# Two layers of linear and differential attention, seven-product feed-forward, and gated embeddings

A Trainium2 kernel in Tile, and a series of changes to it. Each change is traced through the code, then its result is given.

The kernel runs two layers over 1024 tokens of width 1024: gated linear attention in layer 0, differential attention in layer 1, each followed by a feed-forward block and a gated embedding addition. Most fp32 operands are split, many of them by hi_lo, into a high and a low float32r part, and mm3 adds three TensorE products of those parts in PSUM. The feed-forward replaces each 2 × 2 block product by seven products, whose operand sums are formed on VectorE and GpSimd, and it passes its hidden blocks through a_dram to the output products. SBUF tiles come from tagged pools such as pw ("w", 6 slots), ph ("h", 8 slots) and praw ("raw", 4 slots). manual_schedule keeps the code order on TensorE, VectorE, ScalarE and GpSimd, while Tile derives the waits from reads, writes and slots.

## The inputs

The reference program's inputs, by name, type and shape:

~~~text
x: float32 [1, 1024, 1024]
p: float32 [2, 1, 1024, 256]
norm_mix: float32 [2, 1024]
norm_ffn: float32 [2, 1024]
ffn_w_in: float32 [2, 1024, 5632]
ffn_w_out: float32 [2, 2816, 1024]
ple_norm: float32 [2, 1024]
ple_w_gate: float32 [2, 1024, 1024]
ple_w_proj: float32 [2, 256, 1024]
gla_w_in: float32 [1, 1024, 3104]
gla_w_gate_f: float32 [1, 16, 512]
gla_b_gate_f: float32 [1, 512]
gla_w_gate_b: float32 [1, 16, 512]
gla_b_gate_b: float32 [1, 512]
gla_g_out: float32 [1, 256]
gla_w_out: float32 [1, 1024, 1024]
diff_w_in: float32 [1, 1024, 3072]
diff_g_q: float32 [1, 2, 64]
diff_g_k: float32 [1, 2, 64]
diff_lam_q1: float32 [1, 64]
diff_lam_k1: float32 [1, 64]
diff_lam_q2: float32 [1, 64]
diff_lam_k2: float32 [1, 64]
diff_g_sub: float32 [1, 128]
diff_w_out: float32 [1, 1024, 1024]
ssd_w_in: float32 [0, 1024, 6208]
ssd_conv_w: float32 [0, 5, 4096]
ssd_conv_b: float32 [0, 4096]
ssd_dt_bias_f: float32 [0, 32]
ssd_a_log_f: float32 [0, 32]
ssd_dt_bias_b: float32 [0, 32]
ssd_a_log_b: float32 [0, 32]
ssd_d: float32 [0, 32]
ssd_g_norm: float32 [0, 2048]
ssd_w_out: float32 [0, 2048, 1024]
dil_w_in: float32 [0, 1024, 9216]
dil_g_q: float32 [0, 3, 64]
dil_g_k: float32 [0, 3, 64]
dil_w_out: float32 [0, 1024, 1024]
~~~

## The kernel

This version passes the check below. Parts that the changes do not touch are left out, as marked.

~~~python
import itertools
import math
from contextlib import ExitStack
import concourse.bass as bass
import concourse.tile as tile
from concourse import mybir
from concourse._compat import with_exitstack
F32 = mybir.dt.float32
F32R = mybir.dt.float32r
U32 = mybir.dt.uint32
AF = mybir.ActivationFunctionType
ALU = mybir.AluOpType
AX = mybir.AxisListType
PSUM = bass.MemoryType.PSUM
DRAM = bass.MemoryType.DRAM
P = 128
S = 1024
D = 1024
KT = D // P
NT = S // P
DFF = 2816
NJ = DFF // P
NG = NJ // 2
EPS = 1e-6
GH = 4
GDV = 256
CH = 64
NC = S // CH
TAU = 16.0
Q_SCALE = 128 ** -0.5
PACE, PACE_END = 0.67, 0.72
DH = 8
LAMBDA_INIT = 0.8 - 0.6 * math.exp(-0.3)
ATT_SCALE = 64 ** -0.5
ALL = slice(None)
START = """
LX6 GL LX7 SQ6 wvL0 wvL1 SQ7 MU6 LX5 LX3 MU7 wvV0 LX4 zL wgL wvS1 TR6 TR7 SQ5 SQ4 wqL VM7 MU5 LX2 SQ3 zS MU4 TR5 LX1 wgS
# ... lines 38 to 41 left out
def f32(ap):
    return ap.bitcast(F32)
def sl(i, n=P):
    return slice(i * n, (i + 1) * n)
def both(pair, *idx):
    return pair[0][idx], pair[1][idx]
# ... lines 48 to 58 left out
):
# ... lines 60 to 62 left out
    const = ctx.enter_context(tc.tile_pool(name="const", bufs=1))
    praw = ctx.enter_context(tc.tile_pool(name="praw", bufs=4))
    pw = ctx.enter_context(tc.tile_pool(name="pw", bufs=6))
    ph = ctx.enter_context(tc.tile_pool(name="ph", bufs=8))
    tiny = ctx.enter_context(tc.tile_pool(name="tiny", bufs=4))
    psA = ctx.enter_context(tc.tile_pool(name="psA", bufs=2, space=PSUM))
    psB = ctx.enter_context(tc.tile_pool(name="psB", bufs=4, space=PSUM))
    dram = ctx.enter_context(tc.tile_pool(name="dram", bufs=1, space=DRAM))
    mhalf = const.tile([P, 8], F32, name="mhalf")
    bg = const.tile([P, 2, GH], F32, name="bg")
    rs = const.tile([P, GH, NT], F32, name="rs")
    ls = const.tile([P, 2], F32, name="ls")
    neglam = const.tile([P, 1], F32, name="neglam")
    const.tile([P, 24], F32, name="pad0")
    tiny.tile([P, 8], F32, tag="pad", name="pad1")
    ident = const.tile([P, P], F32, name="ident")
    nc.sync.dma_start(ident, c_ident)
    identr = const.tile([P, P], F32R, name="identr")
    nc.vector.tensor_copy(identr, ident)
    nc.vector.memset(mhalf, -0.5)
    def ptA(name):
        return psA.tile([P, 2, 512], F32, tag="A", name=name)
    def ptB(name):
        return psB.tile([P, 512], F32, tag="B", name=name)
    def ht(name, shape=None):
        return ph.tile([P] + (shape or [D]), F32, tag="h", name=name)
    def rawt(name, shape=None):
        return praw.tile([P] + (shape or [D]), F32, tag="raw", name=name)
    def open_pool(name, side="left"):
        return tc.alloc_tile_pool(name=name, bufs=1, side=side, reuse_waits="tile")
    def hi_lo(src, hi, lo, lo_eng=None):
        nc.scalar.copy(hi, src)
        (lo_eng or nc.vector).tensor_tensor(lo, src, f32(hi), ALU.subtract)
    def load_w(src, shape, name, pair=None, lo_eng=None):
        raw = rawt(name + "_raw", shape)
        nc.sync.dma_start(raw, src)
        pair = pair or tuple(pw.tile([P] + shape, F32R, tag="w", name=f"{name}{i}") for i in range(2))
        hi_lo(raw, pair[0], pair[1], lo_eng or nc.gpsimd)
        return pair
    def w_cols(w, k0, nk, c0, ncol):
        return w[k0 * P:(k0 + nk) * P, c0:c0 + ncol].rearrange("(k p) f -> p k f", p=P)
    def load_cols(w, k0, nk, c0, ncol, name):
        return load_w(w_cols(w, k0, nk, c0, ncol), [nk, ncol], name)
    def block_t(pool, name, bufs=2):
        return pool.tile([P, 4, D], F32R, tag="x", name=name, bufs=bufs)
# ... lines 108 to 119 left out
    def mm3(ps, lhs, rhs, start, stop, **kw):
        (lh, ll), (rh, rl) = lhs, rhs
        nc.tensor.matmul(ps, lh, rl, start=start, stop=False, **kw)
        nc.tensor.matmul(ps, ll, rh, start=False, stop=False, **kw)
        nc.tensor.matmul(ps, lh, rh, start=False, stop=stop, **kw)
    def rstd_of(ss, n, scale, name):
        r = tiny.tile([P, n], F32, tag=f"rstd{n}", name=name)
# ... lines 127 to 129 left out
    def load_g(row, name):
        g = const.tile([P, D], F32, tag="grow", name=name)
        nc.sync.dma_start(g, row.partition_broadcast(P))
        return g
# ... lines 134 to 139 left out
    def norm_sq(h, name):
        xn = rawt(name + "_xn")
        ss = tiny.tile([P, 1], F32, tag="ss", name=name + "_ss")
        nc.scalar.activation(xn, h, AF.Square, accum_out=ss)
        return xn, rstd_of(ss, 1, 1.0 / D, name + "_r")
    def norm_mul(xn, r, h, g):
        nc.vector.scalar_tensor_tensor(xn, h, r, g, ALU.mult, ALU.mult)
    def norm_t(h, g, hilo, name):
        xn, r = norm_sq(h, name)
        norm_mul(xn, r, h, g)
        transpose_t(xn, hilo[0], hilo[1], name)
    def half_tiles(pool, half, name, bufs=2):
        return tuple(pool.tile([P, KT, 512], F32R, tag="x", name=f"{name}{half}{i}", bufs=bufs) for i in range(2))
    def hx_t(hx, t):
        return both(hx[t // 4], ALL, ALL, sl(t % 4))
    def hx_kt(hx, k, t):
        return both(hx[t // 4], ALL, k, sl(t % 4))
    def hx_k(hx, k, half):
        return both(hx[half], ALL, k)
    pp_dram = [dram.tile([S, D], F32, name=f"pp_dram{i}") for i in range(2)]
    def load_p(layer, i, raw):
        nc.sync.dma_start(raw, p[layer, 0][:, sl(i, 256)].rearrange("(k p) t -> p k t", p=P))
# ... lines 162 to 166 left out
    def dump(i, h):
        if dbg is not None:
            for t in range(NT):
                nc.sync.dma_start(dbg[i, sl(t), :], h[t])
    def gla(hx, hx_pool, gain):
# ... lines 172 to 174 left out
        scores = pool.tile([P, NT, P], F32, name="scores")
        ob = pool.tile([P, NT, GDV], F32, name="ob")
        wg = pool.tile([P, 2, 512], F32R, name="wg")
# ... lines 178 to 186 left out
        def split_gates():
            raw = gcon.pop("raw")
            nc.scalar.copy(wg, raw)
            nc.vector.tensor_tensor(wg[64:96], raw[64:96], f32(wg[64:96]), ALU.subtract)
        def load_consts():
            c = const.tile([P, D], F32, tag="grow", name="gc")
# ... lines 193 to 198 left out
        o_dram = dram.tile([S, D], F32, name="o_dram")
        r_dram = dram.tile([S, D], F32, name="r_dram")
        zT = pool.tile([P, S], F32R, name="zT")
        class W:
            def __init__(self, c0, ncol, name, pool=pw, tag="w", src=w_in, kt=KT):
                self.c0, self.ncol, self.name, self.pool, self.tag, self.src, self.kt = c0, ncol, name, pool, tag, src, kt
                self.nk = min(KT, 1024 // ncol)
# ... lines 206 to 210 left out
            def split(self, i, eng=nc.gpsimd):
                raw = self.raw.pop(i)
                pools = [(self.pool, self.tag), (self.pool, self.tag) if self.kt == KT else (ph, "h")]
                pair = tuple(z.tile([P, self.nk, self.ncol], F32R, tag=tag, name=f"{self.name}_{i}{j}")
# ... lines 215 to 220 left out
            def parts(self):
                return range(self.kt // self.nk)
            def at(self, k):
                return both(self.pair[k // self.nk], ALL, k % self.nk)
        def trans_proj(w, dst, key, nm):
            t = ht(nm + "T", [2, 512])
            dst[key] = t.rearrange("p a b -> p (a b)")
# ... lines 228 to 247 left out
        def ple_proj(w, nm):
            raw, done = {}, None
            def evac(t, ps):
                for n in range(2):
                    r = pool.tile([P, 512], F32, tag="r", name=f"{nm}o{t}{n}", bufs=2)
                    nc.scalar.copy(r, ps[:, n, :])
                    nc.sync.dma_start(pp_dram[0][sl(t), sl(n, 512)], r)
            def load(i):
                if i < NT // 2:
                    raw[i] = pool.tile([P, 2, 256], F32, tag="v", name=f"{nm}p{i}", bufs=7)
                    load_p(0, i, raw[i])
            def split(t):
                pair = pool.tile([P, 2, 2, P], F32R, tag="v", name=f"{nm}h{t}", bufs=7)
# ... lines 261 to 281 left out
        def v_out(h):
            def emit(t, ps):
                v = pool.tile([P, 2, GDV], F32, tag="v", name=f"v{h}_{t}", bufs=7)
# ... lines 285 to 287 left out
        def r_out(h):
            def emit(t, ps):
                r = pool.tile([P, 2, GDV], F32, tag="r", name=f"r{h}_{t}", bufs=2)
# ... lines 291 to 335 left out
        def gm(h, d, half):
            st["gp", h, d, half] = ps = ptB(f"gps{h}{d}{half}")
            nc.tensor.matmul(ps, wg[:, d, sl(h)], zT[:, sl(half, 512)], start=True, stop=True)
        def ga(h, d, half):
            st["gt", h, d, half] = tmp = rawt(f"gt{h}{d}{half}", [2, 512])
            nc.scalar.activation(tmp[:, 0, :], st["gp", h, d, half], AF.Abs, bias=bg[:, d, h:h + 1])
        def gn(h, d, half):
            nc.vector.tensor_scalar(st["gt", h, d, half][:, 1, :], st.pop(("gp", h, d, half)), bg[:, d, h:h + 1], 0.0,
                                    ALU.add, ALU.min)
        def gx(h, d, half):
            tmp = st["gt", h, d, half]
            nc.scalar.activation(tmp[:, 0, :], tmp[:, 0, :], AF.Exp, scale=-1.0)
        def gl(h, d):
            for half in range(2):
                tmp = st["gt", h, d, half]
                nc.scalar.activation(tmp[:, 0, :], tmp[:, 0, :], AF.Ln, bias=1.0)
        def gs(h, d, half, eng=nc.gpsimd):
            tmp = st["gt", h, d, half]
            eng.tensor_tensor(tmp[:, 1, :], tmp[:, 1, :], tmp[:, 0, :], ALU.subtract)
        def gc(h, d, half):
            if (h, d) not in gate:
                gate[h, d] = (ht(f"B{h}_{d}"), pool.tile([P, 4, NT], F32, tag="mid", name=f"mid{h}_{d}", bufs=4))
# ... lines 358 to 370 left out
        def gal(h, d):
            m = gate[h, d][1]
            nc.scalar.activation(m[:, 2, :], m[:, 2, :], AF.Exp, scale=1.0 / TAU)
        def e(x, i):
            h, d, t = x
            B, m = gate[h, d]
            if i == 0:
                st["ex", x] = pool.tile([P, 2, P], F32, tag="ex", name="ex%d_%d_%d" % x, bufs=2)
            nc.scalar.activation(st["ex", x][:, i, :], B[:, sl(t)], AF.Exp, scale=(1 - 2 * i) / TAU, bias=m[:, 1 - i, t:t + 1])
        def q(x):
            h, d, t = x
            ex = st["ex", x][:, 0, :]
            nc.vector.scalar_tensor_tensor(ex, qT[h][:, sl(t)], Q_SCALE, ex, ALU.mult, ALU.mult)
        def k(x):
            h, d, t = x
            ex = st["ex", x][:, 1, :]
            nc.vector.tensor_tensor(ex, kT[h][:, sl(t)], ex, ALU.mult)
        def pair_t(x, tag, shape, bufs):
            st[tag, x] = tuple(pool.tile([P] + shape, F32R, tag=f"{tag}{i}", name="%s%d%d_%d_%d" % ((tag, i) + x), bufs=bufs)
                               for i in range(2))
        def hi(x):
            pair_t(x, "qk", [2, P], 3)
            nc.scalar.copy(st["qk", x][0], st["ex", x])
        def lo(x):
            qk = st["qk", x]
            nc.vector.tensor_tensor(qk[1], st["ex", x], f32(qk[0]), ALU.subtract)
        def kup(x):
            st["kp", x] = ps = ptB("kups%d_%d_%d" % x)[:, :P]
            nc.tensor.transpose(ps, st["ex", x][:, 1, :], ident)
        def kuh(x):
            pair_t(x, "ku", [P], 2)
            nc.scalar.copy(st["ku", x][0], st["kp", x])
        def kul(x):
            ku = st["ku", x]
            nc.vector.tensor_tensor(ku[1], st.pop(("kp", x)), f32(ku[0]), ALU.subtract)
        def vvh(x):
            pair_t(x, "vv", [GDV], 2)
            nc.scalar.copy(st["vv", x][0], vt[x[0], x[2]])
        def vvl(x):
            vv = st["vv", x]
            nc.vector.tensor_tensor(vv[1], vt[x[0], x[2]], f32(vv[0]), ALU.subtract)
        def sp(x):
            qk = st["qk", x]
            st["sp", x] = ps = ptB("sps%d_%d_%d" % x)[:, :P]
            mm3(ps, both(qk, ALL, 1), both(qk, ALL, 0), True, True)
        def sev(x):
            if x[1] == 1:
                nc.vector.tensor_copy(scores[:, x[2], :], st.pop(("sp", x)))
        def cp(x):
            if x[1] == 0:
                nc.vector.copy_predicated(scores[:, x[2], :], gcon["mf"].bitcast(U32), st.pop(("sp", x)))
        def ph_(x):
            if x[1] == 0:
                pair_t(x, "p", [P], 2)
                nc.scalar.copy(st["p", x][0], scores[:, x[2], :])
        def pl(x):
            if x[1] == 0:
                p_ = st["p", x]
                nc.vector.tensor_tensor(p_[1], scores[:, x[2], :], f32(p_[0]), ALU.subtract)
        def is_first(x):
            return x[2] == (NT - 1 if x[1] else 0)
        def is_last(x):
            return x[2] == (0 if x[1] else NT - 1)
        def prev(x):
            return (x[0], x[1], x[2] + 2 * x[1] - 1)
        def alpha(x):
            return gate[x[0], x[1]][1][:, 2, x[2]:x[2] + 1]
# ... lines 438 to 441 left out
        def w(x):
            if is_last(x):
                return
            st["w", x] = w_ = pool.tile([P, GDV], F32, tag="wst", name="wst%d_%d_%d" % x, bufs=2)
# ... lines 446 to 468 left out
        def oev(x):
            if x[1] == 1 and not is_first(x):
                nc.scalar.copy(ob[:, x[2], :], st.pop(("o", x)))
        def oad(x):
            h, d, t = x
            if d == 0:
                st["oo", x] = o = pool.tile([P, GDV], F32, tag="o", name="o%d_%d_%d" % x, bufs=2)
# ... lines 476 to 499 left out
        def load_z():
            wz["raw"] = raw = rawt("wz_raw", [KT, 32])
            nc.sync.dma_start(raw, w_cols(w_in, 0, KT, 3072, 32))
        def split_z():
            wz["pair"] = pair = tuple(pw.tile([P, KT, P], F32R, tag="w", name=f"wz{i}") for i in range(2))
# ... lines 505 to 515 left out
        def LX(t):
            xs[t] = ht(f"x{t}")
            nc.sync.dma_start(xs[t], x[sl(t), :])
        def GL():
            xs["g"] = load_g(gain, "gm0")
        def SQ(t):
            ss = tiny.tile([P, 1], F32, tag="ss", name=f"nx{t}ss")
            nc.scalar.activation(ptA(f"nx{t}sq").rearrange("p a b -> p (a b)"), xs[t], AF.Square, accum_out=ss)
            rst[t] = rstd_of(ss, 1, 1.0 / D, f"nx{t}r")
        def MU(t):
            nc.vector.scalar_tensor_tensor(xs[t], xs[t], rst.pop(t), xs["g"], ALU.mult, ALU.mult)
        def TR(t):
            transpose_t(xs.pop(t), *hx_t(hx, t), f"nx{t}")
# ... lines 529 to 629 left out
        E = mybir.EngineType
# ... lines 631 to 639 left out
    def out_tiles(hs, h_dram, wo, load, comp, nm):
        src, pair = {}, {}
        for i in range(NT + 2):
# ... lines 643 to 646 left out
            if i < NT:
                hs.append(ht(f"{nm}h{i}"))
                nc.sync.dma_start(hs[i], h_dram[sl(i), :])
            if 1 <= i <= NT:
                pair[i - 1] = tuple(pw.tile([P, KT, P], F32R, tag="w", name=f"{nm}t{i}{j}") for j in range(2))
                transpose_t(src.pop(i - 1), pair[i - 1][0], pair[i - 1][1], f"{nm}t{i - 1}")
            if i < NT:
                src[i] = comp(i)
            if i >= 2:
                t = i - 2
                if (t, -1) in mid:
                    mid[t, -1]()
                for n in range(2):
                    ps = ptA(f"{nm}{t}{n}")[:, 0, :]
                    for k in range(KT):
                        mm3(ps, both(pair[t], ALL, k), both(wo[k], ALL, sl(n, 512)), k == 0, k == KT - 1)
                        if k % 2:
                            yield None
                    nc.vector.tensor_tensor(hs[t][:, sl(n, 512)], hs[t][:, sl(n, 512)], ps, ALU.add)
                    if (t, n) in mid:
                        mid[t, n]()
            yield i - 2
    def ffn(layer, hs, tiles, g, hx_pools, bufs, next_pool, early):
        w_in, w_out = ffn_w_in[layer], ffn_w_out[layer]
        h_mid = dram.tile([S, D], F32, name=f"h_mid{layer}")
        a_dram = dram.tile([8, NG, P, 2, 512], F32, name=f"a_dram{layer}")
        E = mybir.EngineType
        pool = open_pool(f"fx{layer}")
        T = {p: block_t(pool, f"f{layer}T{p}", 4) for p in (1, 2, 7, 6)}
        lo_half, hi_half = sl(0, 512), sl(1, 512)
        st = {}
        def nsq(t):
            nc.sync.dma_start(h_mid[sl(t), :], hs[t])
            if dbg is not None:
                nc.sync.dma_start(dbg[3 * layer, sl(t), :], hs[t])
            junk = pw.tile([P, D], F32, tag="w", name=f"nf{layer}{t}sq")
            ss = tiny.tile([P, 1], F32, tag="ss", name=f"nf{layer}{t}ss")
# ... lines 684 to 686 left out
        def nmul(t):
            nc.vector.scalar_tensor_tensor(st["xn", t], hs[t], st.pop(("r", t)), g, ALU.mult, ALU.mult)
            hs[t] = st.pop(("xn", t))
        def turn(src, t, i):
            ps = ptB(f"nf{layer}{t}t{i}").rearrange("p (k t) -> p k t", t=P)
            for k in range(4):
                nc.tensor.transpose(ps[:, k, :], src[:, sl(k)], ident)
            return ps
        def put(p, src, t, lo_eng=None):
            c = t // 2
            hi_lo(src.rearrange("p (k t) -> p k t", t=P) if len(src.shape) == 2 else src,
                  T[p][:, :, sl(c)], T[p][:, :, sl(4 + c)], lo_eng)
        def flat(ps):
            return ps.rearrange("p k t -> p (k t)")
        def put_x(t):
            if t % 2 == 0:
                for i, p in enumerate((1, 2)):
                    ps = turn(hs[t][:, sl(i, 512)], t, i)
                    put(p, ps, t)
                    nc.scalar.copy(hs[t][:, sl(i, 512)], flat(ps))
                return
            e, o = hs[t - 1], hs[t]
            a, b = (turn(o[:, sl(i, 512)], t, i) for i in range(2))
            t2 = pw.tile([P, 512], F32, tag="w", name=f"nf{layer}{t}t2")
            nc.scalar.copy(o[:, hi_half], flat(b))
            nc.vector.tensor_tensor(e[:, lo_half], flat(a), e[:, lo_half], ALU.subtract)
            nc.vector.tensor_tensor(o[:, lo_half], o[:, hi_half], flat(a), ALU.subtract)
            nc.vector.tensor_tensor(t2, o[:, hi_half], e[:, lo_half], ALU.subtract)
            nc.gpsimd.tensor_tensor(e[:, hi_half], e[:, hi_half], t2, ALU.subtract)
            put(6, t2, t)
            put(7, o[:, lo_half], t)
        def put_y(p, t):
            put(p, {5: hs[t][:, lo_half], 4: hs[t][:, hi_half], 3: hs[t + 1][:, hi_half]}[p], t)
        def load_a(u, i):
            c0 = (u % 2) * DFF + (u // 2) * 256
            st["raw", u, i] = r = rawt(f"f{layer}_{u}a{i}", [4, 256])
            nc.sync.dma_start(r, w_cols(w_in, 4 * i, 4, c0, 256))
        def a_of(u, p):
            r0, r1 = st["raw", u, 0], st["raw", u, 1]
            if p in (5, 6):
                return st["tmp", u][p - 5].rearrange("p (k c) -> p k c", c=P)
            return {1: r0[:, :, 0:P], 7: r0[:, :, P:256], 2: r1[:, :, 0:P], 3: r1[:, :, 0:P], 4: r1[:, :, P:256]}[p]
        def sums_a(u):
            if u == 1:
                st["tmp", u] = [st["cr"][:, 2, hi_half], st["cr"][:, 1, lo_half]]
            else:
                tmp = (pw if u == 0 else ph).tile([P, 2, 512], F32, tag="w" if u == 0 else "h", name=f"f{layer}_{u}s")
                st["tmp", u] = [tmp[:, i, :] for i in range(2)]
            s1, s2 = a_of(u, 5), a_of(u, 6)
            a11, a21, a22 = a_of(u, 1), a_of(u, 7), a_of(u, 4)
            (nc.vector if u == 1 else nc.gpsimd).tensor_tensor(s1, a21, a22, ALU.add)
            nc.gpsimd.tensor_tensor(s2, s1, a11, ALU.subtract)
            nc.gpsimd.tensor_tensor(a21, a11, a21, ALU.subtract)
        def sums_a2(u):
            a12 = a_of(u, 2)
            nc.gpsimd.tensor_tensor(a12, a12, a_of(u, 6), ALU.subtract)
        def split_a(u, p):
            src = a_of(u, p)
            st["a", u, p] = w = pw.tile([P, 2, 4, P], F32R, tag="w", name=f"f{layer}_{u}w{p}")
            hi_lo(src, w[:, 0], w[:, 1])
        def prod(u, p):
            bank = {2: "Z", 5: "Y", 3: "Y"}.get(p, "X")
            if p in (1, 2, 5):
                nm = f"f{layer}_{u}ps{p}"
                st[bank, u] = ptA(nm)[:, 0, :] if p == 1 else ptB(nm)
            ps = st[bank, u]
            w = st.pop(("a", u, p))
            for k in range(4):
                mm3(ps, (w[:, 0, k], w[:, 1, k]), (T[p][:, k, lo_half], T[p][:, k, hi_half]), k == 0 and p in (1, 2, 5), k == 3,
                    skip_group_check=True)
        def evac(u, p):
            u1, u2, u5 = (st["cr"].rearrange("p a (b c) -> p (a b) c", c=512)[:, 3 * (u % 2) + i, :] for i in range(3))
            X, Y, Z = (st.get((b, u)) for b in "XYZ")
            jp = u // 2
            if p in (1, 6, 5):
                nc.scalar.copy(*{1: (u1, X), 6: (u2, X), 5: (u5, Y)}[p])
                if p != 5 or u > 1:
                    return
            if u < 2 and p in (7, 5):
                if p == 7:
                    return
            i, z, part, ps = {2: (0, 0, u1, Z), 7: (1, 1, u5, X), 5: (1, 1, u5, X), 3: (0, 1, u2, Y), 4: (1, 0, None, X)}[p]
            if u % 2 == 0:
                if ("sil", jp, i) not in st:
                    st["sil", jp, i] = ht(f"f{layer}_{jp}sil{i}", [2, 512])
                sil = st["sil", jp, i][:, z, :]
                if part is not None:
                    nc.vector.tensor_tensor(sil, part, ps, ALU.add)
                nc.scalar.activation(sil, ps if part is None else sil, AF.Silu)
            else:
                sil = st["sil", jp, i][:, z, :]
                if part is not None:
                    nc.vector.tensor_tensor(part, part, ps, ALU.add)
                nc.vector.tensor_tensor(sil, sil, ps if part is None else part, ALU.mult)
                if p == 4:
                    later_o.extend(sums_o(jp))
        later_o = []
        def sums_o(jp):
            (x21, x11), (x22, x12) = ((z[:, 0, :], z[:, 1, :]) for z in (st.pop(("sil", jp, i)) for i in range(2)))
            tmp = {}
            def sums(i):
                if i == 0:
                    s12 = ht(f"f{layer}_{jp}o", [2, 512])
                    tmp["s1"], tmp["s2"] = s12[:, 0, :], s12[:, 1, :]
                    nc.vector.tensor_tensor(tmp["s1"], x21, x22, ALU.add)
                elif i == 1:
                    nc.vector.tensor_tensor(x21, x11, x21, ALU.subtract)
                elif i == 2:
                    nc.vector.tensor_tensor(tmp["s2"], tmp["s1"], x11, ALU.subtract)
                else:
                    nc.vector.tensor_tensor(x12, x12, tmp["s2"], ALU.subtract)
            def split(p):
                src = {1: x11, 7: x21, 2: x12, 4: x22, 3: x12}.get(p)
                pair = ht(f"f{layer}_{jp}o{p}", [2, 512]).bitcast(F32R)
                hi_lo(tmp["s1" if p == 5 else "s2"] if src is None else src, pair[:, 0, :], pair[:, 1, :])
                nc.sync.dma_start(a_dram[p, jp], f32(pair))
            return [lambda f=f, i=i: f(i) for f, i in ((sums, 0), (sums, 1), (split, 1), (sums, 2), (split, 7), (split, 2), (split, 4),
                                                       (sums, 3), (split, 5), (split, 6), (split, 3))]
        Y = lambda *pt: [("y",) + z for z in pt]
        seq = [(0, 1), "M", (0, 2), "X", (1, 1), *Y((5, 0)), (1, 2), *Y((5, 2), (3, 0), (4, 0)), (0, 6),
               *Y((5, 4), (3, 2)), (1, 6), *Y((5, 6), (3, 4), (4, 2)), (0, 7), *Y((3, 6), (4, 4)), (1, 7), *Y((4, 6)),
               (0, 5), (1, 5), (0, 3), (1, 3), (0, 4), (1, 4)]
        for u in range(2, NJ):
            seq += [(u, p) for p in (1, 2, 6, 5, 7, 3, 4)]
        prods = [z for z in seq if len(z) == 2]
        def prepare(n):
            u, p = prods[n]
            if p == 1 and u < NJ - 1:
                for i in range(2):
                    load_a(u + 1, i)
            if ("tmp", u) not in st and p in (5, 6, 7):
                sums_a(u)
            split_a(u, p)
            if p == 2:
                st["a12", u] = True
            if ("a12", u) in st and ("tmp", u) in st:
                del st["a12", u]
                sums_a2(u)
        chunks = ((0, 5), (5, 6))
        osteps = [(g, p, j) for g, (_, c) in enumerate(chunks)
                  for p in ((1, 5, 6, 3, 7, 4, 2) if g == len(chunks) - 1 else (1, 5, 6, 3, 7, 2, 4)) for j in range(c)]
        out_h = {}
        def open_out():
            for i in range(4):
                st["blk", i] = pool.tile([P, 4, D], F32, tag="x", name=f"f{layer}blk{i}", bufs=4)
        def b_row(i, j):
            return st["blk", i][:, j, :] if j < 4 else st["blk", 2][:, 2 * i + j - 4, :]
        def load_b(g, i, j):
            nc.sync.dma_start(b_row(i, j), w_out[sl(2 * (chunks[g][0] + j) + i), :])
        def b_of(p, j):
            if p in (1, 7, 2, 3):
                return b_row(p in (2, 3), j)[:, hi_half if p in (7, 3) else lo_half]
            return st["blk", 3].rearrange("p a (b c) -> p (a b) c", c=512)[:, j, :]
        def load_a_pair(n):
            g, p, j = osteps[n]
            st["oa", n] = a = praw.tile([P, 2, 512], F32R, tag="raw", name=f"f{layer}o{n}a")
            nc.sync.dma_start(f32(a), a_dram[p, chunks[g][0] + j])
        def split_o(n):
            g, p, j = osteps[n]
            b = lambda q: b_of(q, j)
            sub = lambda dst, x, y: nc.vector.tensor_tensor(dst, x, y, ALU.subtract)
            st["ob", n] = z = pw.tile([P, 2, 512], F32R, tag="w", name=f"f{layer}o{n}b")
            if p == 6:
                sub(b(6), b(3), b(5))
            hi_lo(b(p), z[:, 0, :], z[:, 1, :])
            if p == 1:
                sub(b(5), b(7), b(1))
            elif p == 6:
                sub(b(4), b(2), b(6))
            elif p == 3:
                sub(b(7), b(3), b(7))
        def out_step(n):
            g, p, j = osteps[n]
            last = j == chunks[g][1] - 1
            if j == 0 and p == 1:
                st["X"] = [z[:, i, :] for z in [ptA(f"f{layer}o{g}x{i}") for i in range(2)] for i in range(2)]
                st["Y"] = [ptB(f"f{layer}o{g}y{i}") for i in range(4)]
            if j == 0 and p == 2 and g == len(chunks) - 1:
                st["Y"] = [z[:, i, :] for z in [ptA(f"f{layer}o{g}z{i}") for i in range(2)] for i in range(2)]
            acc = st["X" if p in (1, 6, 7, 4) else "Y"]
            a, b = st.pop(("oa", n)), st.pop(("ob", n))
            for r in range(4):
                mm3(acc[r], (a[:, 0, sl(r)], a[:, 1, sl(r)]), (b[:, 0, :], b[:, 1, :]), j == 0 and p in (1, 5, 2), last,
                    skip_group_check=True)
                if last and r % 2:
                    for i in (r - 1, r):
                        add_o(g, p, i, acc[i])
        def add_o(g, p, r, ps):
            h = {1: (1, 0), 2: (1, 0), 5: (0, 1), 7: (0, 1), 6: (1, 1), 3: (1, 1), 4: (0, 0)}[p]
            t, half = 2 * r + h[0], h[1]
            if t not in out_h:
                out_h[t] = ht(f"f{layer}h{t}")
            h = out_h[t][:, sl(half, 512)]
            if g == 0 and p in (1, 5, 6, 4):
                nc.scalar.copy(h, ps)
            else:
                nc.vector.tensor_tensor(h, h, ps, ALU.add)
        def residual():
            for t in TILES:
                z = pw.tile([P, D], F32, tag="w", name=f"f{layer}hm{t}")
                nc.sync.dma_start(z, h_mid[sl(t), :])
                yield
                nc.vector.tensor_tensor(out_h[t], out_h[t], z, ALU.add)
        with tc.manual_schedule(engines={E.PE, E.DVE, E.Activation, E.Pool}):
            at = {"mul": 0, "put": 0}
            def advance(t, n):
                if n < 0:
                    while at["mul"] < t:
                        nmul(at["mul"])
                        at["mul"] += 1
                else:
                    behind = t - at["put"]
                    for _ in range(behind if n == 1 or t == NT - 1 else behind > 1):
                        if at["put"] < at["mul"]:
                            put_x(at["put"])
                            at["put"] += 1
                    if (t, n) == (NT - 1, 0):
                        sums_a(0)
                        for i in range(3):
                            prepare(i)
            for t in range(1, NT):
                for n in (-1, 0, 1):
                    mid[t, n] = lambda t=t, n=n: advance(t, n)
            for t in tiles:
                if t is None or t < 0:
# ... lines 912 to 916 left out
            T.update((p, block_t(hx_pools[i % len(hx_pools)], f"f{layer}T{p}", bufs)) for i, p in enumerate((5, 3, 4)))
            st["cr"] = block_t(hx_pools[-1], f"f{layer}cr", bufs).bitcast(F32)
            n = 0
            ready = 3
            for z in seq:
                if z == "M":
                    nmul(NT - 1)
                elif z == "X":
                    put_x(NT - 1)
                elif len(z) == 3:
                    put_y(*z[1:])
                else:
                    while ready < min(n + (4 if n < 6 else 5), len(prods)):
                        prepare(ready)
                        ready += 1
                    if n == len(prods) - 6:
                        open_out()
                        bload = [(0, i, j) for i in range(2) for j in range(chunks[0][1])]
                    if n >= len(prods) - 6:
                        for z0 in bload[:1 if n < len(prods) - 2 else 2]:
                            load_b(*z0)
                        del bload[:1 if n < len(prods) - 2 else 2]
                    if len(prods) - 5 <= n < len(prods) - 2:
                        load_a_pair(n - len(prods) + 5)
                    if n == len(prods) - 3:
                        split_o(0)
                    if n == len(prods) - 2:
                        split_o(1)
                    prod(*z)
                    u, p = z
                    evac(u, p)
                    for _ in range(1 + (u == NJ - 2)):
                        if later_o:
                            later_o.pop(0)()
                    n += 1
            mid.clear()
            later = next_pool()
            for n, (g, p, j) in enumerate(osteps):
                if later_o:
                    later_o.pop(0)()
                if n + 3 < len(osteps):
                    load_a_pair(n + 3)
                if n + 2 < len(osteps):
                    split_o(n + 2)
                    g2, p2, j2 = osteps[n + 2]
                    if p2 in (7, 2) and g2 + 1 < len(chunks):
                        end = chunks[g2 + 1][1] if j2 == chunks[g2][1] - 1 else j2 + 1
                        bload += [(g2 + 1, int(p2 == 2), i) for i in range(j2, end)]
                if bload:
                    load_b(*bload.pop(0))
                if n >= 14 and n % 4 == 0:
                    next(later, None)
                if n == 50:
                    res = residual()
                if n >= 50 and n % 2 == 0:
                    next(res, None)
                out_step(n)
                if g == len(chunks) - 1 and (p, j) == (4, chunks[g][1] - 1):
                    early(0, out_h)
                if g == len(chunks) - 1 and (p, j) == (2, 1):
                    early(1, out_h)
            for _ in later:
                pass
            pool.release()
        return [out_h[t] for t in range(NT)]
    TILES = (0, 2, 4, 6, 1, 3, 5, 7)
    PLACE = {t: i for i, t in enumerate(TILES)}
    def ple_weights(layer, pools, bufs):
        blk = [block_t(pools[i % len(pools)], f"pg{layer}{i}", bufs) for i in range(4)]
        wgt = []
        def load():
            raw = {}
            for i in range(KT + 1):
                if i < KT:
                    raw[i] = pw.tile([P, D], F32, tag="w", name=f"pw{layer}{i}_raw")
                    nc.sync.dma_start(raw[i], ple_w_gate[layer][sl(i), :])
                k = i - 1
                if k >= 0:
                    wgt.append(both(blk[2 * (k // 4):2 * (k // 4) + 2], ALL, k % 4))
                    hi_lo(raw.pop(k), *wgt[k])
                yield
        return wgt, load()
    class Ple:
        def __init__(self, layer, g, wgt):
            self.layer, self.g, self.wgt, self.st = layer, g, wgt, {}
        def sq(self, t):
            nm = f"pn{self.layer}{t}"
            xn = pw.tile([P, D], F32, tag="w", name=nm + "xn")
            ss = tiny.tile([P, 1], F32, tag="ss", name=nm + "ss")
            nc.scalar.activation(xn, self.hs[t], AF.Square, accum_out=ss)
            self.st["xn", t] = xn, rstd_of(ss, 1, 1.0 / D, nm + "r")
        def mul(self, t):
            norm_mul(*self.st["xn", t], self.hs[t], self.g)
        def tr(self, t):
            nm = f"pn{self.layer}{t}"
            self.st["pair", t] = pair = tuple(pw.tile([P, KT, P], F32R, tag="w", name=f"{nm}{i}") for i in range(2))
            transpose_t(self.st.pop(("xn", t))[0], *pair, nm)
        def load(self, t):
            if t < NT:
                self.st["pp", t] = pp = self.scr.tile([P, D], F32, tag="pp", name=f"pl{self.layer}{t}pp", bufs=2)
# ... lines 1017 to 1022 left out
        def add(self, t, n, w=512):
            sig = self.scr.tile([P, 512], F32, tag="sig", name=f"pl{self.layer}{t}s{n}", bufs=2)[:, 0:w]
            nc.scalar.activation(sig, self.st.pop(("g", t, n)), AF.Sigmoid)
            pp, h = (z[:, sl(n, w)] for z in (self.st["pp", t], self.hs[t]))
            nc.vector.tensor_tensor(sig, sig, pp, ALU.mult)
            nc.vector.tensor_tensor(h, h, sig, ALU.add)
        def nsq(self, t):
            nm = f"nd{t}"
            last = PLACE[t] == NT - 1
            junk = (pw if last else praw).tile([P, D], F32, tag="w" if last else "raw", name=nm + "sq")
            ss = tiny.tile([P, 1], F32, tag="ss", name=nm + "ss")
            nc.scalar.activation(junk, self.hs[t], AF.Square, accum_out=ss)
            self.st["nx", t] = self.hs[t] if 4 <= PLACE[t] < NT - 1 else junk, rstd_of(ss, 1, 1.0 / D, nm + "r")
        def nmul(self, t):
            norm_mul(*self.st["nx", t], self.hs[t], self.g2)
        def ntr(self, t, hx):
            transpose_t(self.st.pop(("nx", t))[0], *hx_t(hx, PLACE[t]), f"nd{t}")
    class Values:
        def __init__(self):
            self.raws, self.wv = {}, {}
            self.dram = dram.tile([S, D], F32, name="v_dram")
# ... lines 1044 to 1051 left out
        def blocks(self, hx, between):
            for b in range(4):
                for half in range(2):
# ... lines 1055 to 1069 left out
                    v = pw.tile([P, 4, 256], F32, tag="w", name=f"dvo{b}{half}")
# ... lines 1071 to 1073 left out
    def diff(hx, hx_pools, h_dram, val, between):
        w_in, w_out = diff_w_in[0], diff_w_out[0]
        pool = open_pool("diff")
        o_dram = dram.tile([S, D], F32, name="od_dram")
        gd = const.tile([P, D], F32, tag="grow", name="gd")
# ... lines 1079 to 1093 left out
        N = DH * NT
        DRAIN = 0
# ... lines 1096 to 1103 left out
        def split_v(h):
            if h < DH:
                vs[h] = tuple(pw.tile([P, NT, P], F32R, tag="w", name=f"dv{h}{j}") for j in range(2))
                nc.scalar.copy(vs[h][0], raws["h", h])
        def lo_v(h, part):
            c = sl(part, 4)
            nc.vector.tensor_tensor(vs[h][1][:, c], raws["h", h][:, c], f32(vs[h][0][:, c]), ALU.subtract)
# ... lines 1111 to 1115 left out
        def split_hi(hh, i):
            if hh < DH:
                src, tag = (ph, "h") if hh % 2 else (pw, "w")
                pair = tuple(src.tile([P, 4, 256], F32R, tag=tag, name=f"dw{hh}{i}{j}") for j in range(2))
                wq[hh, i] = pair
                nc.scalar.copy(pair[0], raws[hh, i])
        def split_lo(hh, i, eng, part=None):
            if hh < DH:
                pair, raw = wq[hh, i], raws[hh, i]
                c = ALL if part is None else sl(part, 2)
                eng.tensor_tensor(pair[1][:, c], raw[:, c], f32(pair[0][:, c]), ALU.subtract)
        def qkt(i, c):
# ... lines 1128 to 1134 left out
            if c == 0:
                st["mx", i] = (tiny.tile([P, 2], F32, tag="mx", name=f"da{i}mx"),
                               tiny.tile([P, 2], F32, tag="l", name=f"da{i}l"))
        def mx(i, c):
            nc.vector.tensor_reduce(st["mx", i][0][:, c:c + 1], st["s", i, c], AX.XY, ALU.max, negate=True)
# ... lines 1140 to 1143 left out
        def coef(i):
            l = st.pop(("mx", i))[1]
            r = tiny.tile([P, 2], F32, tag="rl", name=f"da{i}r", bufs=8)
            nc.vector.reciprocal(r, l)
            cf = tiny.tile([P, 1], F32, tag="cf", name=f"da{i}cf")
            nc.vector.scalar_tensor_tensor(cf, l[:, 0:1], neglam, r[:, 1:2], ALU.mult, ALU.mult)
            st["r", i], st["cf", i] = r, cf
        def d(i):
            e = st["e", i, 0]
            (nc.gpsimd if i >= N - DRAIN else nc.vector).scalar_tensor_tensor(e, st.pop(("e", i, 1)), st.pop(("cf", i)), e, ALU.mult, ALU.add)
# ... lines 1154 to 1158 left out
        def hi(i, j):
            m, q = divmod(i, 2)
            if q == 0 and j == 0:
                st["dt", m] = tuple(pool.tile([P, KT, 2, P], F32R, tag=f"dt{z}", name=f"da{m}dt{z}") for z in range(2))
# ... lines 1163 to 1175 left out
        def oc(m):
            st["oT", m] = oT = pool.tile([P, 2, P], F32, tag="oT", name=f"da{m}oT")
            nc.scalar.copy(oT, st.pop(("av", m))[:, 0:256].rearrange("p (a t) -> p a t", t=P))
# ... lines 1179 to 1183 left out
        def ocp(m):
            nc.scalar.copy(st["oT", m], st.pop(("ob", m))[:, 0:2, :])
        def sq2(m):
            oT = st["oT", m]
            st["o", m] = o = pool.tile([P, 2, P], F32, tag="o", name=f"da{m}o")
            st["ss", m] = ss = tiny.tile([P, 2], F32, tag="ss2", name=f"da{m}ss")
# ... lines 1190 to 1202 left out
        def pmm(u):
# ... lines 1204 to 1207 left out
            st["rope", u] = rope = pool.tile([P, 2, 64], F32, tag="rope", name=f"rope{u}", bufs=2)
# ... lines 1209 to 1215 left out
        def red(u):
            st["ss4", u] = ss = tiny.tile([P, 4], F32, tag="ss4", name=f"dp{u}ss")
            nc.vector.tensor_reduce(ss, g4(st["p", u][:, 0, :]), AX.X, ALU.add)
        def rstd(u):
            st["r4", u] = rstd_of(st.pop(("ss4", u)), 4, 1.0 / 64, f"dp{u}r")
        def n(u):
            qk = g4(st["p", u][:, 1, :])
            nc.vector.tensor_tensor(qk, qk, st.pop(("r4", u)).unsqueeze(2).broadcast_to([P, 4, 64]), ALU.mult)
        def g(u):
            qk = st["p", u][:, 1, :]
            nc.gpsimd.tensor_tensor(qk, qk, gqk, ALU.mult)
        def ab(u):
# ... lines 1228 to 1230 left out
            for s in range(2):
                nc.gpsimd.tensor_tensor(sw(b)[:, :, s, :], sw(qk)[:, :, 1 - s, :],
                                        rope[:, 1:2, sl(s, 32)].broadcast_to([P, 4, 32]), ALU.mult)
        def add(u):
            tmp = st["p", u]
            nc.gpsimd.tensor_tensor(tmp[:, 2, :], tmp[:, 2, :], tmp[:, 3, :], ALU.add)
        def hlh(u):
            a = g4(st["p", u][:, 2, :])
            hl = pool.tile([P, 640], F32R, tag="hl", name=f"hl{u}", bufs=2)
# ... lines 1240 to 1260 left out
        def tkc(u):
            h, t = divmod(u, NT)
            if t == 0:
                kst[h] = pool.tile([P, 4, S], F32R, tag="kst", name=f"kst{h}", bufs=2)
            nc.scalar.copy(kst[h][:, :, sl(t)], f32(st.pop(("tk", u))))
        def tqc(u):
            qs[u] = pool.tile([P, 2, P], F32R, tag="q", name=f"dq{u}", bufs=9)
            nc.scalar.copy(qs[u], f32(st.pop(("tq", u))[:, 0:2, :]))
# ... lines 1269 to 1308 left out
        MIN = (22, 18, 13, 8, 3, 0)
# ... lines 1310 to 1335 left out
        def ple_proj():
            wt = pool.tile([P, 4, D], F32R, tag="kst", name="wp1", bufs=2)
# ... lines 1338 to 1345 left out
            def split(i):
                pair = pw.tile([P, 2, 2, 256], F32R, tag="w", name=f"pp1h{i}")
# ... lines 1348 to 1355 left out
            for t in range(NT):
                for n in range(2):
# ... lines 1358 to 1360 left out
                    r = pool.tile([P, 640], F32R, tag="hl", name=f"pp1o{t}{n}", bufs=2).bitcast(F32)[:, 0:512]
# ... lines 1362 to 1370 left out
        def load_o(t):
            do[t] = rawt(f"do{t}")
            nc.sync.dma_start(do[t], o_dram[sl(t), :])
        E = mybir.EngineType
# ... lines 1375 to 1400 left out
    h_dram = dram.tile([S, D], F32, name="h_dram")
    for layer in range(2):
# ... lines 1403 to 1405 left out
        def ple_pool():
            wgt, gen = ple_weights(layer, pools, 4 // len(pools))
            ple["it"] = Ple(layer, load_g(ple_norm[layer], f"gp{layer}"), wgt)
            return gen
        def early(i, out_h):
            it = ple["it"]
            it.hs = out_h
            if i == 0:
                it.sq(TILES[0])
                it.mul(TILES[0])
                it.sq(TILES[1])
            else:
                it.tr(TILES[0])
# ... lines 1419 to 1427 left out
        if layer == 0:
            val = Values()
            it.g2 = scr.tile([P, D], F32, name="g2")
            nc.sync.dma_start(it.g2, norm_mix[1].partition_broadcast(P))
        E = mybir.EngineType
# ... lines 1433 to 1435 left out
            def store(t, c0, c1):
                for d in (dst,) if dbg is None else (dst, dbg[3 * layer + 2]):
                    nc.sync.dma_start(d[sl(t), c0:c1], hs[t][:, c0:c1])
# ... lines 1439 to 1479 left out
_INS = ['x', 'p', 'norm_mix', 'norm_ffn', 'ffn_w_in', 'ffn_w_out', 'ple_norm', 'ple_w_gate', 'ple_w_proj',
# ... lines 1481 to 1483 left out
_OUTS = [((1, 1024, 1024), 'float32')]
_LAYOUT = {'p': (0, 1, 3, 2)}
# ... lines 1486 to 1499 left out
def kernel(**inputs):
# ... lines 1501 to 1510 left out
    for name, a in given.items():
        arrays[f"in_{name}_dram"] = a
        args.append(nc.dram_tensor(f"in_{name}_dram", a.shape, _mybir.dt.from_np(a.dtype), kind="ExternalInput").ap())
    for i, (shape, dtype) in enumerate(_OUTS):
        dt = _mybir.dt.from_np(_np.dtype(dtype))
        args.append(nc.dram_tensor(f"out_{i}_dram", shape, dt, kind="ExternalOutput").ap())
# ... lines 1517 to 1521 left out
~~~

## The check

Each version is built for the chip and then run in the instruction-level simulator with its race detector on. The run must end, and the outputs must be finite and agree with the reference within bounds. A version can fail by a data race (a PSUM bank conflict among them), a semaphore race, a deadlock, NaN or inf, wrong values, a read of memory that it has not written, or a refusal by the build. The simulator fills memory that was never written with NaN and refuses most reads of bytes that still belong to an earlier tile. Tile gives a tile its slot at its first write; tiles of one tag take their slots in the order in which the code first writes them, while other ready work may be reordered; a deadlock over slots is found when the kernel is built.

## Change 1, to the kernel above

~~~diff
--- before.py
+++ after.py
@@ -959,9 +959,8 @@
                 if n + 2 < len(osteps):
                     split_o(n + 2)
                     g2, p2, j2 = osteps[n + 2]
-                    if p2 in (7, 2) and g2 + 1 < len(chunks):
-                        end = chunks[g2 + 1][1] if j2 == chunks[g2][1] - 1 else j2 + 1
-                        bload += [(g2 + 1, int(p2 == 2), i) for i in range(j2, end)]
+                    if p2 in (7, 2) and g2 + 1 < len(chunks) and j2 < chunks[g2 + 1][1]:
+                        bload.append((g2 + 1, int(p2 == 2), j2))
                 if bload:
                     load_b(*bload.pop(0))
                 if n >= 14 and n % 4 == 0:
~~~

The change queues, at each split_o step with p2 of 7 or 2, only row j2 of the next chunk, provided j2 is below that chunk's count, in place of a range of rows. Two things are to be checked: whether every b_row that split_o reads in the second chunk has been loaded by load_b, and whether each load_b overwrites a row only after its last first-chunk read.

With `chunks = ((0, 5), (5, 6))`, j2 runs from 0 to 4 in the first chunk, so the guard j2 < 6 removes nothing. Steps with p2 of 7 queue (1, 0, 0) to (1, 0, 4), and steps with p2 of 2 queue (1, 1, 0) to (1, 1, 4). That is ten rows, while the second chunk reads six pairs, or twelve. `b_row(0, 5)` is row 1 of st["blk", 2] and `b_row(1, 5)` is row 3. In either chunk j = 4 reaches only rows 0 and 2, so rows 1 and 3 are never written.

Row set 0 is last read by the p == 7 split and set 1 by the p == 2 split. Each load_b is queued after that split, so the overwrites are in order.

The break comes at split_o(40), which is g = 1, p = 1, j = 5: `nc.scalar.copy(hi, src)` reads row 1 of st["blk", 2]. The blk tiles are first written in the order 0, 3, 2, 1, and the products finish T[1], T[2], T[6], T[7] in that order. The bytes read are still those of T[6].

Verdict: it reads memory that it has not written, or goes out of bounds.

Result: the version read memory that it had not written, or went out of bounds.

~~~text
RuntimeError: Attempt to read data for sbuf tensor f0blk2_9722 (id: 1352) accessed memory that's potentially conflicting with
  - f0T6_5951 (line 107, id: 977)
~~~

## Change 2, to the kernel above

~~~diff
--- before.py
+++ after.py
@@ -34,7 +34,7 @@
 ATT_SCALE = 64 ** -0.5
 ALL = slice(None)
 START = """
-LX6 GL LX7 SQ6 wvL0 wvL1 SQ7 MU6 LX5 LX3 MU7 wvV0 LX4 zL wgL wvS1 TR6 TR7 SQ5 SQ4 wqL VM7 MU5 LX2 SQ3 zS MU4 TR5 LX1 wgS
+GL LX6 LX7 SQ6 wvL0 wvL1 SQ7 MU6 LX5 LX3 MU7 wvV0 LX4 zL wgL wvS1 TR6 TR7 SQ5 SQ4 wqL VM7 MU5 LX2 SQ3 zS MU4 TR5 LX1 wgS
 MU3 VM6 TR4 VM5 wqV SQ2 wkL MU2 LX0 SQ1 TR3 SQ0 MU1 VM4 MU0 TR2 ZM1 TR1 wkS TR0 CL VM3 gm11 gm01 ZM0 ga11 gn11 Q1 ga01
 gm10 gx01 ga10 gm00 gx11 gn10 gx10 gn01 ga00 gn00 C-6 gx00 gl1 gl0 gs01 F gs10 gc10 K1 gs11 gc01 gs00 gc11 gc00 gd1 VM1
 C-5 Q0 gd0 K0 C-4 C-3 C-2 VM0 gal0 VM2 gal1 C-1
@@ -716,7 +716,9 @@
             put(6, t2, t)
             put(7, o[:, lo_half], t)
         def put_y(p, t):
-            put(p, {5: hs[t][:, lo_half], 4: hs[t][:, hi_half], 3: hs[t + 1][:, hi_half]}[p], t)
+            src, eng = {5: (hs[t][:, lo_half], nc.vector), 4: (hs[t][:, hi_half], nc.vector),
+                        3: (hs[t + 1][:, hi_half], nc.vector if t == NT - 2 else nc.gpsimd)}[p]
+            put(p, src, t, eng)
         def load_a(u, i):
             c0 = (u % 2) * DFF + (u // 2) * 256
             st["raw", u, i] = r = rawt(f"f{layer}_{u}a{i}", [4, 256])
@@ -727,14 +729,16 @@
                 return st["tmp", u][p - 5].rearrange("p (k c) -> p k c", c=P)
             return {1: r0[:, :, 0:P], 7: r0[:, :, P:256], 2: r1[:, :, 0:P], 3: r1[:, :, 0:P], 4: r1[:, :, P:256]}[p]
         def sums_a(u):
-            if u == 1:
+            if u == 0:
+                st["tmp", u] = [st["cr"][:, 3, z] for z in (lo_half, hi_half)]
+            elif u == 1:
                 st["tmp", u] = [st["cr"][:, 2, hi_half], st["cr"][:, 1, lo_half]]
             else:
-                tmp = (pw if u == 0 else ph).tile([P, 2, 512], F32, tag="w" if u == 0 else "h", name=f"f{layer}_{u}s")
+                tmp = ht(f"f{layer}_{u}s", [2, 512])
                 st["tmp", u] = [tmp[:, i, :] for i in range(2)]
             s1, s2 = a_of(u, 5), a_of(u, 6)
             a11, a21, a22 = a_of(u, 1), a_of(u, 7), a_of(u, 4)
-            (nc.vector if u == 1 else nc.gpsimd).tensor_tensor(s1, a21, a22, ALU.add)
+            nc.gpsimd.tensor_tensor(s1, a21, a22, ALU.add)
             nc.gpsimd.tensor_tensor(s2, s1, a11, ALU.subtract)
             nc.gpsimd.tensor_tensor(a21, a11, a21, ALU.subtract)
         def sums_a2(u):
@@ -822,7 +826,7 @@
             if ("a12", u) in st and ("tmp", u) in st:
                 del st["a12", u]
                 sums_a2(u)
-        chunks = ((0, 5), (5, 6))
+        chunks = ((0, 6), (6, 5))
         osteps = [(g, p, j) for g, (_, c) in enumerate(chunks)
                   for p in ((1, 5, 6, 3, 7, 4, 2) if g == len(chunks) - 1 else (1, 5, 6, 3, 7, 2, 4)) for j in range(c)]
         out_h = {}
@@ -846,11 +850,11 @@
             b = lambda q: b_of(q, j)
             sub = lambda dst, x, y: nc.vector.tensor_tensor(dst, x, y, ALU.subtract)
             st["ob", n] = z = pw.tile([P, 2, 512], F32R, tag="w", name=f"f{layer}o{n}b")
-            if p == 6:
-                sub(b(6), b(3), b(5))
             hi_lo(b(p), z[:, 0, :], z[:, 1, :])
             if p == 1:
                 sub(b(5), b(7), b(1))
+            elif p == 5:
+                sub(b(6), b(3), b(5))
             elif p == 6:
                 sub(b(4), b(2), b(6))
             elif p == 3:
@@ -901,7 +905,6 @@
                             put_x(at["put"])
                             at["put"] += 1
                     if (t, n) == (NT - 1, 0):
-                        sums_a(0)
                         for i in range(3):
                             prepare(i)
             for t in range(1, NT):
@@ -933,9 +936,9 @@
                         open_out()
                         bload = [(0, i, j) for i in range(2) for j in range(chunks[0][1])]
                     if n >= len(prods) - 6:
-                        for z0 in bload[:1 if n < len(prods) - 2 else 2]:
+                        for z0 in bload[:2 if n < len(prods) - 1 else 1]:
                             load_b(*z0)
-                        del bload[:1 if n < len(prods) - 2 else 2]
+                        del bload[:2 if n < len(prods) - 1 else 1]
                     if len(prods) - 5 <= n < len(prods) - 2:
                         load_a_pair(n - len(prods) + 5)
                     if n == len(prods) - 3:
@@ -945,23 +948,22 @@
                     prod(*z)
                     u, p = z
                     evac(u, p)
-                    for _ in range(1 + (u == NJ - 2)):
-                        if later_o:
-                            later_o.pop(0)()
+                    if later_o:
+                        later_o.pop(0)()
                     n += 1
             mid.clear()
             later = next_pool()
             for n, (g, p, j) in enumerate(osteps):
-                if later_o:
-                    later_o.pop(0)()
+                for _ in range(2):
+                    if later_o:
+                        later_o.pop(0)()
                 if n + 3 < len(osteps):
                     load_a_pair(n + 3)
                 if n + 2 < len(osteps):
                     split_o(n + 2)
                     g2, p2, j2 = osteps[n + 2]
-                    if p2 in (7, 2) and g2 + 1 < len(chunks):
-                        end = chunks[g2 + 1][1] if j2 == chunks[g2][1] - 1 else j2 + 1
-                        bload += [(g2 + 1, int(p2 == 2), i) for i in range(j2, end)]
+                    if p2 in (7, 2) and g2 + 1 < len(chunks) and j2 < chunks[g2 + 1][1]:
+                        bload.append((g2 + 1, int(p2 == 2), j2))
                 if bload:
                     load_b(*bload.pop(0))
                 if n >= 14 and n % 4 == 0:
~~~

The change swaps the chunk sizes, moves the u == 0 sums into st["cr"], forms b(6) at p == 5, and alters engines and the pacing of bload and later_o. Two things are to be checked: whether st["cr"] exists and its row 3 is otherwise unused while sums_a(0)'s results live, and whether all twelve first-chunk rows arrive before split_o reads them, with every blk tile getting a slot.

`st["cr"]` is made just before `n = 0`. advance still calls `prepare(i)` for 0 to 2, but those products have p of 1 or 2, and prepare calls sums_a only for p in (5, 6, 7). The first such product is prods[4], (0, 6), prepared at n = 1. In 512-wide pieces of `st["cr"]`, evac uses 0 to 2 and 3 to 5, and u == 1's sums use 5 and 2. Row 3 is pieces 6 and 7, which nothing else names.

bload holds twelve rows: five products load two each, the last loads one, and (0, 1, 5) goes at output step 0. Set 0 is complete at len(prods) - 4, one product before split_o(0). Set 1 is first read by `sub(b(6), b(3), b(5))` in split_o(6) at step 4, and its row 5 at step 9. That subtraction stands after hi_lo has split b(5), whose place it takes. The second chunk reads five rows a set, and the guard j2 < 5 queues exactly those, each after its row's last first-chunk read.

The blk tiles are first written in the order 0, 2, 1, 3. The products finish T[1], T[2], T[6] and T[7] at len(prods) - 7, - 6, - 5 and - 3. Block 3 waits for product (21, 7), whose split_a ran four products earlier, so nothing circles.

Verdict: it passes the check.

Result: the version passed the check.

## Change 3, to the kernel above

~~~diff
--- before.py
+++ after.py
@@ -846,8 +846,6 @@
             b = lambda q: b_of(q, j)
             sub = lambda dst, x, y: nc.vector.tensor_tensor(dst, x, y, ALU.subtract)
             st["ob", n] = z = pw.tile([P, 2, 512], F32R, tag="w", name=f"f{layer}o{n}b")
-            if p == 6:
-                sub(b(6), b(3), b(5))
             hi_lo(b(p), z[:, 0, :], z[:, 1, :])
             if p == 1:
                 sub(b(5), b(7), b(1))
~~~

The change removes from split_o the subtraction that forms b(6) from b(3) and b(5) at the start of a p == 6 step. Two things are to be checked: whether piece j of st["blk", 3] holds b(3) minus b(5) when hi_lo splits b(6), and whether the b(4) then formed from b(2) and b(6) has the value that the p == 4 product needs.

b_of maps p of 4, 5 and 6 to one place, piece j of st["blk", 3]. At p == 1, `sub(b(5), b(7), b(1))` writes b(7) - b(1) there. The p == 5 steps split it and leave it alone, and no other line of split_o writes the piece before p == 6. So at p == 6 hi_lo splits b(7) - b(1) a second time, where the product needs b(3) - b(5). The bytes are written and ordered, so nothing is refused; only the operand is wrong.

`sub(b(4), b(2), b(6))` then gives b(2) - b(7) + b(1) in place of b(2) - b(3) + b(7) - b(1). b(3) is missing and two signs are turned, so the p == 4 product is wrong as well.

st["X"] accumulates p of 1, 6, 7 and 4, and a start is given only for `p in (1, 5, 2)`. The wrong sixth product therefore stays in every later X sum. add_o puts these sums into blocks (1, 1), (0, 1) and (0, 0), three of four, in both chunks and both layers. The errors are as large as the weights themselves: the output is finite and wrong.

Verdict: it gives wrong values.

Result: the version gave wrong values.

~~~text
output 0 (1, 1024, 1024): relative error 1.471e+00 (under 2e-2 is asked for); farthest at (0, 679, 763): 12.074178695678711 for -2.9746201038360596
~~~

## Change 4, on top of change 2

~~~diff
--- before.py
+++ after.py
@@ -738,7 +738,7 @@
                 st["tmp", u] = [tmp[:, i, :] for i in range(2)]
             s1, s2 = a_of(u, 5), a_of(u, 6)
             a11, a21, a22 = a_of(u, 1), a_of(u, 7), a_of(u, 4)
-            nc.gpsimd.tensor_tensor(s1, a21, a22, ALU.add)
+            (nc.vector if u == 1 else nc.gpsimd).tensor_tensor(s1, a21, a22, ALU.add)
             nc.gpsimd.tensor_tensor(s2, s1, a11, ALU.subtract)
             nc.gpsimd.tensor_tensor(a21, a11, a21, ALU.subtract)
         def sums_a2(u):
@@ -835,8 +835,10 @@
                 st["blk", i] = pool.tile([P, 4, D], F32, tag="x", name=f"f{layer}blk{i}", bufs=4)
         def b_row(i, j):
             return st["blk", i][:, j, :] if j < 4 else st["blk", 2][:, 2 * i + j - 4, :]
-        def load_b(g, i, j):
-            nc.sync.dma_start(b_row(i, j), w_out[sl(2 * (chunks[g][0] + j) + i), :])
+        def load_b(g, i):
+            jp, c = chunks[g]
+            for j in range(c):
+                nc.sync.dma_start(b_row(i, j), w_out[sl(2 * (jp + j) + i), :])
         def b_of(p, j):
             if p in (1, 7, 2, 3):
                 return b_row(p in (2, 3), j)[:, hi_half if p in (7, 3) else lo_half]
@@ -872,25 +874,16 @@
             for r in range(4):
                 mm3(acc[r], (a[:, 0, sl(r)], a[:, 1, sl(r)]), (b[:, 0, :], b[:, 1, :]), j == 0 and p in (1, 5, 2), last,
                     skip_group_check=True)
-                if last and r % 2:
-                    for i in (r - 1, r):
-                        add_o(g, p, i, acc[i])
-        def add_o(g, p, r, ps):
+                if last and (g, p) != (0, 1):
+                    add_o(p, r, acc[r])
+        def add_o(p, r, ps):
             h = {1: (1, 0), 2: (1, 0), 5: (0, 1), 7: (0, 1), 6: (1, 1), 3: (1, 1), 4: (0, 0)}[p]
-            t, half = 2 * r + h[0], h[1]
-            if t not in out_h:
+            h = out_h[2 * r + h[0]][:, sl(h[1], 512)]
+            nc.vector.tensor_tensor(h, h, ps, ALU.add)
+        def load_h():
+            for t in sorted(range(NT), key=lambda t: t % 2 == 0):
                 out_h[t] = ht(f"f{layer}h{t}")
-            h = out_h[t][:, sl(half, 512)]
-            if g == 0 and p in (1, 5, 6, 4):
-                nc.scalar.copy(h, ps)
-            else:
-                nc.vector.tensor_tensor(h, h, ps, ALU.add)
-        def residual():
-            for t in TILES:
-                z = pw.tile([P, D], F32, tag="w", name=f"f{layer}hm{t}")
-                nc.sync.dma_start(z, h_mid[sl(t), :])
-                yield
-                nc.vector.tensor_tensor(out_h[t], out_h[t], z, ALU.add)
+                nc.sync.dma_start(out_h[t], h_mid[sl(t), :])
         with tc.manual_schedule(engines={E.PE, E.DVE, E.Activation, E.Pool}):
             at = {"mul": 0, "put": 0}
             def advance(t, n):
@@ -932,15 +925,12 @@
                     while ready < min(n + (4 if n < 6 else 5), len(prods)):
                         prepare(ready)
                         ready += 1
-                    if n == len(prods) - 6:
+                    if n == len(prods) - 5:
                         open_out()
-                        bload = [(0, i, j) for i in range(2) for j in range(chunks[0][1])]
-                    if n >= len(prods) - 6:
-                        for z0 in bload[:2 if n < len(prods) - 1 else 1]:
-                            load_b(*z0)
-                        del bload[:2 if n < len(prods) - 1 else 1]
-                    if len(prods) - 5 <= n < len(prods) - 2:
-                        load_a_pair(n - len(prods) + 5)
+                        load_b(0, 0)
+                        load_b(0, 1)
+                        for q in range(3):
+                            load_a_pair(q)
                     if n == len(prods) - 3:
                         split_o(0)
                     if n == len(prods) - 2:
@@ -957,21 +947,21 @@
                 for _ in range(2):
                     if later_o:
                         later_o.pop(0)()
+                if n == 5:
+                    load_h()
+                if n == 10:
+                    for r in range(4):
+                        add_o(1, r, st["X"][r])
                 if n + 3 < len(osteps):
                     load_a_pair(n + 3)
                 if n + 2 < len(osteps):
                     split_o(n + 2)
-                    g2, p2, j2 = osteps[n + 2]
-                    if p2 in (7, 2) and g2 + 1 < len(chunks) and j2 < chunks[g2 + 1][1]:
-                        bload.append((g2 + 1, int(p2 == 2), j2))
-                if bload:
-                    load_b(*bload.pop(0))
+                    if osteps[n + 2][1:] == (2, 0) and g + 1 < len(chunks):
+                        load_b(g + 1, 0)
+                    if osteps[n + 2][1:] == (4, 0) and g + 1 < len(chunks):
+                        load_b(g + 1, 1)
                 if n >= 14 and n % 4 == 0:
                     next(later, None)
-                if n == 50:
-                    res = residual()
-                if n >= 50 and n % 2 == 0:
-                    next(res, None)
                 out_step(n)
                 if g == len(chunks) - 1 and (p, j) == (4, chunks[g][1] - 1):
                     early(0, out_h)
~~~

The change loads each weight row set with one load_b call, fills out_h from h_mid through load_h at n == 5, and delays the first p == 1 addition to n == 10. Two things are to be checked: whether every sums_o tile of tag "h" is written before load_h claims its eight slots, and whether st["X"] holds exactly the p == 1 sums when the delayed add_o reads it.

evac(21, 4) adds eleven entries to later_o, and the pop after it runs the first. Ten remain, seven of them splits with an "h" tile each. The output loop pops two per step, so they are all issued at steps 0 to 4. At n == 5 nothing is left to pop, and only then does load_h ask for its eight tiles. Each of those waits only for a sil, sum or pair tile whose last readers and `nc.sync.dma_start(a_dram[p, jp], f32(pair))` stand earlier in the code.

The first chunk has six columns, so p of 1 fills st["X"] at steps 0 to 5. Steps 6 to 11 have p of 5 and write st["Y"], which is made of ptB tiles, separate from the ptA tiles of X. The next write into X is step 12, with p of 6. The add_o calls at n == 10 stand between, and `(g, p) != (0, 1)` keeps the sum from being added at step 5 as well. The PSUM page of the Trainium skill allows a synchronised read amid an accumulation group, and the sixth product then adds onto the same sums. load_b(1, 0) stands after the last p == 7 split of the first chunk and load_b(1, 1) after its last p == 2 split, so neither overwrites rows that are still to be read.

Verdict: it passes the check.

Result: the version passed the check.

## Change 5, on top of change 4

~~~diff
--- before.py
+++ after.py
@@ -716,9 +716,7 @@
             put(6, t2, t)
             put(7, o[:, lo_half], t)
         def put_y(p, t):
-            src, eng = {5: (hs[t][:, lo_half], nc.vector), 4: (hs[t][:, hi_half], nc.vector),
-                        3: (hs[t + 1][:, hi_half], nc.vector if t == NT - 2 else nc.gpsimd)}[p]
-            put(p, src, t, eng)
+            put(p, {5: hs[t][:, lo_half], 4: hs[t][:, hi_half], 3: hs[t + 1][:, hi_half]}[p], t)
         def load_a(u, i):
             c0 = (u % 2) * DFF + (u // 2) * 256
             st["raw", u, i] = r = rawt(f"f{layer}_{u}a{i}", [4, 256])
@@ -729,16 +727,14 @@
                 return st["tmp", u][p - 5].rearrange("p (k c) -> p k c", c=P)
             return {1: r0[:, :, 0:P], 7: r0[:, :, P:256], 2: r1[:, :, 0:P], 3: r1[:, :, 0:P], 4: r1[:, :, P:256]}[p]
         def sums_a(u):
-            if u == 0:
-                st["tmp", u] = [st["cr"][:, 3, z] for z in (lo_half, hi_half)]
-            elif u == 1:
+            if u == 1:
                 st["tmp", u] = [st["cr"][:, 2, hi_half], st["cr"][:, 1, lo_half]]
             else:
-                tmp = ht(f"f{layer}_{u}s", [2, 512])
+                tmp = (pw if u == 0 else ph).tile([P, 2, 512], F32, tag="w" if u == 0 else "h", name=f"f{layer}_{u}s")
                 st["tmp", u] = [tmp[:, i, :] for i in range(2)]
             s1, s2 = a_of(u, 5), a_of(u, 6)
             a11, a21, a22 = a_of(u, 1), a_of(u, 7), a_of(u, 4)
-            (nc.vector if u == 1 else nc.gpsimd).tensor_tensor(s1, a21, a22, ALU.add)
+            nc.gpsimd.tensor_tensor(s1, a21, a22, ALU.add)
             nc.gpsimd.tensor_tensor(s2, s1, a11, ALU.subtract)
             nc.gpsimd.tensor_tensor(a21, a11, a21, ALU.subtract)
         def sums_a2(u):
~~~

The change returns put_y's subtractions to the vector engine, puts the u == 0 sums in a pw tile instead of st["cr"], and forms s1 for u == 1 on gpsimd. Two things are to be checked: whether tag "w" can seat that tile beside the split_a and put_x tiles without a circular wait, and whether u == 1's sums in st["cr"] are read before evac overwrites those halves.

sums_a(0) is reached from prepare(4) at n = 1, after out_tiles has ended. While n < 6 the loop prepares up to n + 3, so at most four split_a tiles are live, each released by its own product. After prod(0, 2) comes put_x(NT - 1): live then are the tiles of (1, 1), (1, 2) and (0, 6), the sums tile, the `junk` tile of nsq that is now hs[7], and t2, all six slots. At n = 5 live are (1, 6), (0, 7), (1, 7), (0, 5), the sums tile and that `junk` tile, again six. The sums tile is last read by split_a(0, 5) at n = 5, and only from n = 6 is a fifth split_a tile live. Every slot's last reader precedes the tile that takes it, so no wait circles.

u == 1's s1 is piece 5 and s2 piece 2 of `st["cr"]`, in 512-wide pieces. s2 is read by split_a(1, 6) and sums_a2(1) at n = 2, and evac(0, 5) writes piece 2 at n = 8. s1 is read by split_a(1, 5) at n = 6, and evac(1, 5) writes piece 5 at n = 9. evac(1, 7) returns without touching it.

Verdict: it passes the check.

Result: the version passed the check.
